# A change to a kernel

A Trainium2 kernel in raw Bass. Each change is traced through the code before it is run; then its result is given, and at the end why.

## The inputs

From the reference program:

~~~python
D_MODEL = 1024
BATCH = 1
SEQ = 512
DEPTH = 1
CTX_LEN = 256
GRID_W = 64
EPS = 1e-6
HEAD_DIM = 64
ROPE_THETA = 10000.0
ATT_HEADS = 8
ATT_KV_HEADS = 2
ATT_GROUP = ATT_HEADS // ATT_KV_HEADS
WINDOW = 128
ATT_BLOCK = 128
ATT_Q_W = ATT_HEADS * HEAD_DIM
ATT_KV_W = ATT_KV_HEADS * HEAD_DIM
SSM_HEADS = 8
SSM_HEAD_DIM = 64
SSM_INNER = SSM_HEADS * SSM_HEAD_DIM
SSM_GROUPS = 2
SSM_STATE = 64
SSM_CONV = 3
SSM_CHUNK = 128
SSM_BC_W = SSM_GROUPS * SSM_STATE
SSM_XBC_W = SSM_INNER + 2 * SSM_BC_W
DT_MIN = 0.001
DT_MAX = 0.1
FNET_GROUPS = 8
FNET_GROUP_DIM = 64
FNET_WIDTH = FNET_GROUPS * FNET_GROUP_DIM
SCONV_WIDTH = 512
SCONV_K = 3
N_BRANCHES = 4
BRANCH_W = 512
IN_SIZES = (ATT_Q_W, ATT_KV_W, ATT_KV_W, SSM_INNER, SSM_XBC_W, 2 * SSM_HEADS, FNET_WIDTH, 3 * SCONV_WIDTH)
IN_PROJ_W = sum(IN_SIZES)
N_EXPERTS = 32
N_EXPERT_GROUPS = 8
EXPERTS_PER_GROUP = N_EXPERTS // N_EXPERT_GROUPS
TOP_K = 2
D_EXPERT = 512
EXPERT_BLOCK = 128
~~~

The reference program's inputs, by name, type and shape:

~~~text
x: float32 [1, 512, 1024]
c: float32 [1, 1024]
ctx: float32 [1, 256, 1024]
c_ctx: float32 [1024]
norm1_w: float32 [1, 1024]
norm2_w: float32 [1, 1024]
w_ada: float32 [1, 1024, 6144]
b_ada: float32 [1, 6144]
w_in: float32 [1, 1024, 4112]
attn_sink: float32 [1, 8]
ssm_conv_w: float32 [1, 3, 768]
ssm_conv_b: float32 [1, 768]
ssm_dt_bias: float32 [1, 2, 8]
ssm_a_log: float32 [1, 2, 8]
ssm_d: float32 [1, 8]
ssm_norm_w: float32 [1, 512]
sconv_w: float32 [1, 3, 512]
w_gate: float32 [1, 1024, 4096]
b_gate: float32 [1, 4096]
w_branch: float32 [1, 4, 512, 1024]
w_o: float32 [1, 1024, 1024]
w_router: float32 [1024, 32]
router_bias: float32 [32]
moe_w1: float32 [1, 32, 1024, 512]
moe_w3: float32 [1, 32, 1024, 512]
moe_w2: float32 [1, 32, 512, 1024]
final_norm_w: float32 [1024]
~~~

## The kernel

This version passes the check below. Parts that the changes do not touch are left out, as marked.

~~~python
from contextlib import ExitStack
import numpy as np
import concourse.bass as bass
from concourse import mybir
F32 = mybir.dt.float32
FR = mybir.dt.float32r
I32 = mybir.dt.int32
U32 = mybir.dt.uint32
ALU = mybir.AluOpType
ACT = mybir.ActivationFunctionType
AX = mybir.AxisListType
P = 128
D, KD = 1024, 8
S, NCH = 512, 4
SC, NCC = 256, 2
EPS = 1e-6
NEG = -1.0e30
HD = 64
NE, NG, EPG = 32, 8, 4
BLK = 128
MAXU = 2 * S // BLK + NE - 1
SLOTS = 3
UNIT = 4096
TILE = 1024
RING, HI_RING = 5, 3
ROUNDS = MAXU // SLOTS
HALF = BLK // 2
NTAB = 2 * (MAXU + 3)
C_ID, C_LE, C_GE, C_LT, C_GT, C_ONE, C_PERM, C_BD, C_MASK = 0, 128, 256, 384, 512, 640, 768, 896, 1152
C_N = C_MASK + 7 * 128
Q_G1, Q_G2, Q_GF, Q_BADA, Q_BG, Q_CW, Q_CB, Q_SW, Q_SN, Q_C, Q_EPS, Q_EPS4, Q_ZERO, Q_IOTA, Q_DUMP, Q_DST = (
    0, 8, 16, 24, 72, 104, 122, 128, 140, 144, 160, 161, 162, 163, 164, 165)
Q_N = 173
R_DTB, R_ALOG, R_D, R_SINK, R_RB, R_IE, R_IG, R_IB, R_IH = 0, 16, 32, 40, 48, 80, 112, 120, 248
R_N = 376
MIX_ORDER = (3, 2, 0, 1)
def timeline():
# ... lines 38 to 40 left out
    def tile(*jobs):
        nonlocal t, macc
        t += [*jobs, ("macc", macc)]
        if macc > 4 and macc % 4 == 1:
            t += [("mod", macc // 4)]
        macc += 1
# ... lines 47 to 57 left out
        tile(("bg", m))
    for i in range(4):
        tile(("zk", i))
    t += [("macc", 31)] + [("z", c) for c in range(NCH)]
    t += [("xtr", c) for c in (4, 5, 0, 1, 2, 3)] + [("btr", 0), ("btr", 1), ("mod", 8)]
    att_step = 0
    def attention():
        nonlocal att_step
        h, att_step = att_step, att_step + 1
        return ([("S", h)] * (h < 32) + [("T", h - 2)] * (2 <= h < 34) + [("O", h - 3)] * (3 <= h < 35))
    t += [("V", 0), ("V", 1), ("F", 0)] + attention() + [("V", 2), ("F", 1)] + attention()
    t += [("V", 3), ("F", 2)] + attention() + [("F", 3)] + attention()
    ssm = [("st", d, k) for k in range(5) for d in range(2)]
    for c in range(NCH):
        for g in range(2):
            ssm += [("G", c, g), ("seg", c, g, 0), ("seg", c, g, 1), ("yoff", c, g), ("y", c, g)]
    ssm += [("ynorm",)] + [None] * 3 + [("ytr", c) for c in range(NCH)]
    point = 0
    def side():
        nonlocal point
        point += 1
        if point % 2 == 1 and att_step < 35:
            return attention()
        if ssm and (point % 2 == 0 or point % 4 == 3 or len(ssm) < 5):
            return [x for x in [ssm.pop(0)] if x]
        return []
# ... lines 84 to 93 left out
def tile_of(s):
    k = s[0]
    if k in ("xbc", "xbcc"):
        return "xbc", s[1]
    if k in ("k", "kc", "v", "vc"):
        return (k[0],)
    if k in ("fu", "q", "cg", "sx", "bg", "zk", "gate", "wo", "macc"):
        return s
    if k == "proj":
        return "branch", s[1], s[2] // 2
    return None
def is_split(x):
    return x[0] not in ("v", "macc", "branch")
def tile_order():
    steps, order, first, last = timeline(), [], {}, {}
# ... lines 109 to 125 left out
def bank_plan(steps):
    used, plan, rot = {}, {}, 0
# ... lines 128 to 132 left out
        elif k in ("gate", "proj", "O"):
            b = ("gate", "proj", "O").index(k)
        elif k in ("S", "srow"):
# ... lines 136 to 140 left out
        elif k in ("V", "T"):
            b = 5
        elif k in ("xtr", "btr", "F", "ytr"):
            b = 3 + s[1] % 2 * 4
        elif k in ("G", "y") and s[1] >= 2:
# ... lines 146 to 150 left out
        elif k in ("ssqc", "rtt"):
# ... lines 152 to 154 left out
        elif k in ("ynorm", "macc", "zk", "rtk"):
# ... lines 156 to 161 left out
            b = 7
        elif k == "cnt":
            b = 2
        elif k == "tab":
            b = 2
        else:
            b = 7
        used[b] = used.get(b, 0) + 1
        plan[s] = (b, used[b])
    return plan
def head(h):
    blk, g, j = h // 8, (h // 4) % 2, h % 4
    if blk == 0:
        return blk, g, j, [0, 1, 4, 5], 3 * P
    keys = [4, 5] + [c for c in (blk - 1, blk, blk + 1) if c < NCH]
    return blk, g, j, keys, 0
def hd_index(h):
    return h // 4 % 2 * 4 + h % 4
def chunk_cols(c):
    return c * P if c < NCH else S + 2 + (c - NCH) * P
class Tally:
    def __init__(self, eng):
        self.eng, self.count, self.last = eng, {}, None
    def __call__(self, sem, value=None):
        n = self.count.get(sem.name, 0) + 1 if value is None else value
        self.count[sem.name] = n
        self.last = (sem, n)
        return sem, 1
    def settle(self):
        if self.last:
            self.eng.wait_ge(*self.last)
            self.last = None
def build(nc, xT, ctxT, adaw, stream, consts, cossin, dft, cols, rows, wdt, wrt, wa, wb, w2, h2d, ybuf, outT):
    ctx = ExitStack()
    BASE = 16512
    def at(name, off, shape, dt=F32):
        return nc.alloc_sbuf_tensor_at(name, shape, dt, offset=BASE + off)
# ... lines 199 to 215 left out
    sq = at("sq", 49152, [P, 12, S])
    ropet = at("ropet", 65536, [P, 4, S])
    V = at("V", 65536, [P, 2, NCH * 256])
    E = at("E", 65536, [P, 2, S])
    Am = at("Am", 65536 + 4096, [P, 2, S])
    pads = at("pads", 73728, [P, 2, 772])
    acc = at("acc", 73728 + 6176, [P, 2, 772])
    th = at("th", 73728 + 12352, [P, 2, 772])
    sc = at("sc", 73728, [P, 3, 640])
    PT = at("PT", 73728 + 7680, [P, 640])
    gth = at("gth", 73728 + 10240, [P, S])
    xdd = at("xdd", 73728 + 12288, [P, S])
    ytmp = at("ytmp", 73728 + 14336, [P, 3, 256])
    amx = at("amx", 73728 + 17408, [P, 32, 8])
    xbcT = at("xbcT", 92288, [P, 6, 770])
    prevS = at("prevS", 92288, [P, 2, NCH, 256])
    tmpS = at("tmpS", 92288 + 8192, [P, 2, 256])
    Gm = at("Gm", 92288 + 10240, [P, 2, P])
    uT = at("uT", 110784, [P, NCH, S])
    attT = at("attT", 118976, [P, 4, S])
    qT = at("qT", 127168, [P, 4, S])
    dts = at("dts", 127168, [P, 8, 96])
    ssmT = at("ssmT", 127168, [P, 4, S])
    kT = at("kT", 135360, [P, S])
    kcT = at("kcT", 137408, [P, SC])
    vt = at("vt", 138432, [P, 6, P])
# ... lines 242 to 247 left out
    H = at("H", 177344, [P, KD, S])
    CT = at("CT", 193728, [P, C_N])
    o = 193728 + C_N * 4
    def up(n):
        return (n + 31) // 32 * 32
    QC = at("QC", o, [P, Q_N]); o += up(Q_N * 4)
    RW = at("RW", o, [P, R_N]); o += up(R_N * 4)
    WDT = at("WDT", o, [P, KD, 16]); o += up(512)
    rsx = at("rsx", o, [P, S]); macc = [at("macc0", o, [P, S]), at("macc1", 170176, [P, S])]; mtmp = at("mtmp", o, [P, S]); o += up(2048)
    rsc = at("rsc", o, [P, SC]); o += up(1024)
    mods = at("mods", o, [P, 48, 2]); o += up(384)
    A1 = at("A1", o, [P, KD, 2]); o += up(64)
    half = at("half", o, [P, 56]); o += up(224)
    sil = at("sil", o, [P, 16]); o += up(64)
    dtv = at("dtv", o, [P, 6, 16]); o += up(384)
    dta = at("dta", o, [P, 6, 16]); o += up(384)
    ea = at("ea", o, [P, 16]); o += up(64)
    dec = at("dec", o, [P, 6, 48]); o += up(1152)
    wdd = at("wdd", o, [P, 6, 16]); o += up(384)
    cds = at("cds", o, [P, 6, 2, 4]); o += up(192)
    sqw = at("sqw", o, [P, 1]); o += 32
    yst = at("yst", o, [P, 12]); o += up(64)
    assert o <= 229368 - BASE, o
    ering = at("ering", 0, [P, SLOTS, 3, UNIT])
    sqs = at("sqs", 32768, [P, KD, S])
    hA = at("hA", 81920, [P, KD, S])
    dg = at("dg", 73728, [P, KD, P])
    srow = at("srow", 77824, [P, D])
    h2t = at("h2t", 114688, [P, NCH, D])
    m0 = SLOTS * 3 * UNIT * 4
    WR = at("WR", m0, [P, KD, NE]); m0 += 1024
    swk = at("swk", m0, [P, KD, NE]); g16 = at("g16", m0, [P, 4, NCH, 16]); m0 += 1024
# ... lines 280 to 316 left out
    psum = ctx.enter_context(nc.psum_tensor("psum", [P, 8, 512], F32))
    def bk(b, n=1):
        return psum[:, b:b + n, :].rearrange("p b n -> p (b n)")
    steps = timeline()
    plan = bank_plan(steps)
    full = [ctx.enter_context(nc.semaphore(f"bank_full{i}")) for i in range(8)]
    empty = [ctx.enter_context(nc.semaphore(f"bank_read{i}")) for i in range(8)]
    def sem(name):
        return ctx.enter_context(nc.semaphore(name))
# ... lines 326 to 333 left out
    dve_c, act_c, pool_c = sem("dve_chain"), sem("act_chain"), sem("pool_chain")
# ... lines 335 to 339 left out
    smax_ready, exp_done, prob_ready = sem("smax_ready"), sem("exp_done"), sem("prob_ready")
# ... lines 341 to 369 left out
    def place(x):
        return ada_ring[:, raw_index[x] % 2, :] if x[0] == "macc" else ring[:, raw_index[x] % RING, :]
    def hi_place(x):
        return ring_hi[:, split_index[x] % HI_RING, :]
    def lo_place(x):
        return ring_lo[:, raw_index[x] % RING, :]
    def arrived(eng, x):
        n = 2 if x[0] == "macc" else RING
        i = raw_index[x]
        eng.wait_ge((ada_tile if x[0] == "macc" else tile_in)[i % n], 16 * (i // n + 1))
    def released(eng, x):
        s = last_use[x]
        if s[0] == "macc":
            eng.wait_ge(macc_ready, s[1] + 1)
        elif s[0] == "zk" and s[1] < 3:
            eng.wait_ge(zk_done, s[1] + 1)
        else:
            job_full(eng, ("z", 3) if s[0] == "zk" else s)
    def job_full(eng, s):
        b, n = plan[s]
        eng.wait_ge(full[b], n)
    def job_read(eng, s):
        b, n = plan[s]
        eng.wait_ge(empty[b], n)
    def claim(eng, s):
        b, n = plan[s]
        if n > 1:
            eng.wait_ge(empty[b], n - 1)
        return b
# ... lines 399 to 459 left out
        for h, last in enumerate((n, nh)):
# ... lines 461 to 470 left out
    def _(pe):
        def mm(out, lhsT, rhs, start, stop):
            return nc.tensor.matmul(out, lhsT, rhs, start=start, stop=stop)
        ID = CT[:, C_ID:C_ID + P]
        def three(out, w_hi, w_lo, h_hi, h_lo, start, stop):
            mm(out, w_hi, h_hi, start, False)
            mm(out, w_hi, h_lo, False, False)
            return mm(out, w_lo, h_hi, False, stop)
        def to_columns(u):
            job_read(pe, ("mr", u))
            if u == 0:
                pe.wait_ge(const_in, 16)
            for j in range(4):
                o = (4 * u + j) * 2
                ins = mm(bk(0)[:, o:o + 2], modrow[:, u, j * P:j * P + P], CT[0:2, C_ID:C_ID + 2], True, True)
            return ins
        def split_there(x):
            pe.wait_ge(hi_ready, split_index[x] + 1)
            pe.wait_ge(lo_ready, split_index[x] + 1)
        def project(s, cols, x, ctx_side):
            b = claim(pe, s)
            hi, lo = hi_place(x), lo_place(x)
            h_hi, h_lo = (hchi, hclo) if ctx_side else (Hhi, Hlo)
            for k in range(KD):
                ins = three(bk(b)[:, 0:cols], hi[:, k * P:k * P + P], lo[:, k * P:k * P + P], h_hi[:, k, :], h_lo[:, k, :],
                            k == 0, k == KD - 1)
            return ins.then_inc(full[b], 1)
        for s in steps:
# ... lines 499 to 580 left out
            elif k0 == "rot":
                b = claim(pe, s)
                job_read(pe, ("k",) if s[1] == 0 else ("q", s[1] - 1))
                mm(bk(b), CT[:, C_PERM:C_PERM + P], ropet[:, s[1] % 2, :], True, True).then_inc(full[b], 1)
            elif k0 == "dec":
                b = claim(pe, s)
# ... lines 587 to 637 left out
            elif k0 == "G":
# ... lines 639 to 641 left out
                mm(bk(b)[:, 0:P], xbcT[g * 64:g * 64 + 64, 4, o:o + P], xbcT[g * 64:g * 64 + 64, 5, o:o + P],
                   True, True).then_inc(full[b], 1)
            elif k0 == "seg":
                c, g, d = s[1:]
                b = claim(pe, s)
                pe.wait_ge(am_ready, 2 * (2 * c + g) + d + 1)
                m = C_GT if d == 0 else C_LT
                mm(bk(b), CT[:, m:m + P], Am[:, d, :], True, True).then_inc(full[b], 1)
            elif k0 == "yoff":
                c, g = s[1:]
# ... lines 652 to 667 left out
                ins.then_inc(full[b], 1)
            elif k0 == "ytr":
                b = claim(pe, s)
                c = s[1]
                pe.wait_ge(ynorm_done, c + 1)
                for m in range(4):
                    ins = nc.tensor.transpose(bk(b)[:, m * P:m * P + P], zs[:, c, m * P:m * P + P], ID)
                ins.then_inc(full[b], 1)
            elif k0 == "S":
                blk, g, j, keys, _ = head(s[1])
                b = claim(pe, s)
                if s[1] == 0:
                    pe.wait_ge(rope_ready, 5)
                    job_read(pe, ("kc",))
                rows_ = slice(g * 64, g * 64 + 64)
                for i, c in enumerate(keys):
                    rhs = kT[rows_, c * P:c * P + P] if c < NCH else kcT[rows_, (c - NCH) * P:(c - NCH) * P + P]
                    ins = mm(bk(b, 2)[:, i * P:i * P + P], qT[rows_, j, blk * P:blk * P + P], rhs, True, True)
                ins.then_inc(full[b], 1)
            elif k0 == "T":
                h = s[1]
                b = claim(pe, s)
                pe.wait_ge(prob_ready, h + 1)
                for i in range(len(head(h)[3])):
                    ins = nc.tensor.transpose(bk(b, 2)[:, i * P:i * P + P], sc[:, h % 3, i * P:i * P + P], ID)
                ins.then_inc(full[b], 1)
            elif k0 == "O":
                h = s[1]
                blk, g, j, keys, _ = head(h)
                b = claim(pe, s)
                job_read(pe, ("T", h))
                if h == 0:
                    job_read(pe, ("vc",))
                for i, c in enumerate(keys):
                    ins = mm(bk(b)[g * 64:g * 64 + 64, 0:P], vt[:, c, g * 64:g * 64 + 64], PT[:, i * P:i * P + P],
                             i == 0, i == len(keys) - 1)
                ins.then_inc(full[b], 1)
            elif k0 == "gate":
                split_there(s)
                project(s, S, s, False)
            elif k0 == "proj":
                n, d = s[1:]
                b = claim(pe, s)
                if d == 0:
                    job_read(pe, {3: ("bg", 3), 2: ("F", 3), 0: ("O", 31), 1: ("ytr", 3)}[n])
                if d % 2 == 0:
                    arrived(pe, tile_of(s))
                src = {3: scT, 2: uT, 0: attT, 1: ssmT}[n]
                for k in range(4):
                    o = k * 256 + d % 2 * P
                    ins = mm(bk(b), place(tile_of(s))[:, o:o + P], src[:, k, :], k == 0, k == 3)
                ins.then_inc(full[b], 1)
            elif k0 == "wo":
                d = s[1]
# ... lines 722 to 780 left out
            elif k0 == "bexp":
                b = claim(pe, s)
                pe.wait_ge(bex_ready, 1)
                mm(bk(b)[0:1, 0:P], bec[:, 0:1], ID, True, True).then_inc(full[b], 1)
            elif k0 == "tab":
                b = claim(pe, s)
# ... lines 787 to 790 left out
        XT, HB, AT, YB = [bk(0), bk(1)], [bk(2), bk(3)], [bk(4), bk(5)], [bk(6), bk(7)]
        def tokens_in(h, count):
            pe.wait_ge(xr_in[h], 16 * count)
            for q in range(4):
                ins = nc.tensor.transpose(XT[h][:, q * P:q * P + P], xr[h][:, q * P:q * P + P], ID)
            ins.then_inc(xt_full[h], 1)
        def up_and_gate(h, j, count, arrived_at):
            pe.wait_ge(xs_ready[h], count)
            for k in range(KD):
                if k % 4 == 0:
                    pe.wait_ge(w_in[j][k // 4], arrived_at)
                o = k % 4 * P + k // 4 * HALF
                for c in range(2):
                    w = (k % 4 * 2 + c) * S
                    ins = mm(HB[h][c * HALF:c * HALF + HALF, :], xs_[h][:, o:o + HALF], ering[:, j, k // 4, w:w + S],
                             k == 0, k == KD - 1)
            ins.then_inc(h_full[h], 1)
        def act_turn(h, count):
            pe.wait_ge(act_ready[h], count)
            for q in range(2):
                ins = nc.tensor.transpose(AT[h][:, q * P:q * P + P], sg[h][:, q * P:q * P + P], ID)
            ins.then_inc(at_full[h], 1)
# ... lines 813 to 866 left out
    def _(act):
        t = Tally(act)
        def A(out, in_, f, **kw):
            return nc.scalar.activation(out, in_, f, **kw)
# ... lines 871 to 879 left out
        def split_hi(i):
            x = split_tiles[i]
            arrived(act, x)
            if i >= HI_RING:
                released(act, split_tiles[i - HI_RING])
            A(hi_place(x), place(x), ACT.Copy).then_inc(*t(hi_ready))
            t.settle()
        for s in steps:
# ... lines 888 to 891 left out
            if k0 in ("ssq", "ssqc"):
                b, _n = plan[s]
                job_full(act, s)
                n, out = (S, rsx) if k0 == "ssq" else (SC, rsc)
                A(out[:, :], bk(b)[:, 0:n], ACT.Sqrt, scale=1.0 / D, bias=QC[:, Q_EPS:Q_EPS + 1]).then_inc(*t(empty[b], plan[s][1]))
            elif k0 == "mr":
                b, _n = plan[s]
                job_full(act, s)
                A(modrow[:, s[1], :], bk(b)[0:2, :], ACT.Copy).then_inc(*t(empty[b], plan[s][1]))
            elif k0 == "dtr":
                b, _n = plan[s]
                job_full(act, s)
                o, n = (0, S) if s[1] == 0 else (S, SC)
                A(dtrow[:, o:o + n], bk(b)[0:16, 0:n], ACT.Copy).then_inc(*t(empty[b], plan[s][1]))
            elif s == ("mod", 0):
                for w, dst in enumerate((Hx, hcx)):
                    for k in range(KD):
                        act.wait_ge(hm_ready, w * KD + k + 1)
                        A(dst[:, k, :], dst[:, k, :], ACT.Identity, bias=mods[:, k, w:w + 1]).then_inc(*t(h_ready))
                act.wait_ge(h_ready, 2 * KD)
                for k in range(KD):
                    A(Hhi[:, k, :], Hx[:, k, :], ACT.Copy).then_inc(*t(hhi_ready))
                split_hi(0)
                for k in range(NCH):
                    A(hchi[:, 2 * k:2 * k + 2, :], hcx[:, 2 * k:2 * k + 2, :], ACT.Copy).then_inc(*t(hhi_ready))
                split_hi(1)
            elif k0 in ("xbc", "xbcc"):
# ... lines 919 to 925 left out
                if k0 == "xbc":
                    A(pads[:, m % 2, 1:1 + S], bk(b), ACT.Copy).then_inc(*t(empty[b], plan[s][1]))
                else:
                    A(pads[:, m % 2, S + 3:S + 3 + SC], bk(b)[:, 0:SC], ACT.Copy).then_inc(*t(empty[b], plan[s][1]))
                    for mm_ in ([m - 1] if m else []) + ([m] if m == 5 else []):
                        act.wait_ge(conv_done, mm_ + 1)
# ... lines 932 to 934 left out
            elif k0 in ("k", "q"):
# ... lines 936 to 938 left out
                if i >= 2:
                    act.wait_ge(rope_ready, i - 1)
                A(ropet[:, i % 2, :], bk(b), ACT.Copy).then_inc(*t(empty[b], plan[s][1]))
            elif k0 in ("kc", "v", "vc", "fu"):
                b, _n = plan[s]
# ... lines 944 to 946 left out
                n = SC if k0 in ("kc", "vc") else S
                A(out, bk(b)[:, 0:n], ACT.Copy).then_inc(*t(empty[b], plan[s][1]))
            elif k0 == "dt":
                act.wait_ge(dt_abs, 1)
                A(dts[:, 2, :], dts[:, 1, :], ACT.Exp, scale=-1.0).then_inc(*t(dt_exp))
            elif k0 == "dec":
                b, _n = plan[s]
                job_full(act, s)
                A(dec[:, :, :].rearrange("p a n -> p (a n)"), bk(b)[:, 0:288], ACT.Exp).then_inc(*t(empty[b], plan[s][1]))
            elif k0 == "cg":
                m = s[1]
# ... lines 958 to 961 left out
                else:
                    job_read(act, ("sx", m - 1))
                A(th[:, 0, 0:S], bk(b), ACT.Copy).then_inc(*t(empty[b], plan[s][1]))
            elif k0 == "z":
                c = s[1]
# ... lines 967 to 973 left out
            elif k0 in ("xtr", "btr"):
                b, _n = plan[s]
                job_full(act, s)
                if k0 == "xtr":
                    A(xs[:, s[1], :], bk(b), ACT.Copy).then_inc(*t(empty[b], plan[s][1]))
                else:
                    A(btm[:, 3 * s[1]:3 * s[1] + 3, :].rearrange("p a n -> p (a n)"), bk(b)[:, 0:384],
                      ACT.Copy).then_inc(*t(empty[b], plan[s][1]))
            elif k0 == "V":
                ft = s[1]
                b, _n = plan[s]
                job_full(act, s)
                if ft == 0:
                    act.wait_ge(rope_ready, 5)
                if ft >= 2:
                    job_full(act, ("F", ft - 2))
                A(V[:, ft % 2, :], bk(b, 2), ACT.Copy).then_inc(*t(empty[b], plan[s][1]))
            elif k0 == "S":
                h = s[1]
                W = len(head(h)[3]) * P
                act.wait_ge(smax_ready, h + 1)
                A(sc[:, h % 3, 0:W], sc[:, h % 3, 0:W], ACT.Exp, bias=amx[:, h, 1:2],
                  accum_out=amx[:, h, 2:3]).then_inc(*t(exp_done))
                A(amx[:, h, 3:4], RW[:, R_SINK + hd_index(h):R_SINK + hd_index(h) + 1], ACT.Exp,
                  bias=amx[:, h, 1:2]).then_inc(*t(exp_done))
            elif k0 == "T":
                h = s[1]
                b, _n = plan[s]
                W = len(head(h)[3]) * P
                job_full(act, s)
                if h == 0:
                    job_read(act, ("z", 3))
                else:
                    job_full(act, ("O", h - 1))
                A(PT[:, 0:W], bk(b, 2)[:, 0:W], ACT.Copy).then_inc(*t(empty[b], plan[s][1]))
            elif k0 == "seg":
                c, g, d = s[1:]
                b, _n = plan[s]
                job_full(act, s)
                if 2 * c + g == 0:
                    job_full(act, ("F", 3))
                else:
                    job_full(act, ("y", (2 * c + g - 1) // 2, (2 * c + g - 1) % 2))
                A(E[:, d, :], bk(b), ACT.Exp).then_inc(*t(empty[b], plan[s][1]))
            elif k0 == "ynorm":
                act.wait_ge(y_done, 8)
                for c in range(NCH):
                    t.settle()
                    A(E[:, 0, :], zs[:, c, :], ACT.Square, accum_out=yst[:, c:c + 1]).then_inc(*t(ysq_done))
                act.wait_ge(ysq_done, NCH)
                A(yst[:, 4:8], yst[:, 0:4], ACT.Sqrt, scale=1.0 / S, bias=QC[:, Q_EPS4:Q_EPS4 + 1]).then_inc(*t(ystd))
            elif k0 == "gate":
                n, d = s[1:]
# ... lines 1027 to 1031 left out
                else:
                    job_read(act, ("z", 3))
                    act.wait_ge(half_ready, 1)
                A(gth[:, :], bk(b), ACT.Tanh, scale=0.5, bias=half[:, n * 8 + d:n * 8 + d + 1]).then_inc(*t(empty[b], plan[s][1]))
            elif k0 == "proj" and s[1] == MIX_ORDER[-1]:
                k = s[2]
                act.wait_ge(merge_done, 3 * KD + k + 1)
                A(mhi[:, k, :], merged[:, k, :], ACT.Copy).then_inc(*t(mhi_ready))
            elif k0 == "wo":
                d = s[1]
                job_read(act, s)
                A(sqs[:, d, :], H[:, d, :], ACT.Square).then_inc(*t(sq2_ready))
                A(hA[:, d, :], H[:, d, :], ACT.Copy, scale=A1[:, d, 1:2]).then_inc(*t(ha_ready))
            elif k0 == "srow":
                b, _n = plan[s]
                job_full(act, s)
                A(srow[:, :], bk(b, 2), ACT.Copy).then_inc(*t(empty[b], plan[s][1]))
            elif k0 == "ssq2":
                b, _n = plan[s]
                job_full(act, s)
                A(rst[:, 0, :], bk(b)[:, 0:8].rearrange("p (c t) -> p c t", t=2)[:, :, 0], ACT.Sqrt, scale=1.0 / D,
                  bias=QC[:, Q_EPS:Q_EPS + 1]).then_inc(*t(empty[b], plan[s][1]))
            elif k0 == "h2tr":
                b, _n = plan[s]
                job_full(act, s)
                act.wait_ge(rst_ready, 1)
                A(h2t[:, s[1], :], bk(b, 2), ACT.Copy, scale=rst[:, 1, s[1]:s[1] + 1]).then_inc(*t(empty[b], plan[s][1]))
            elif k0 == "rt":
                b, _n = plan[s]
                job_full(act, s)
                A(lgT[:, :], bk(b)[0:NE, :], ACT.Copy).then_inc(*t(empty[b], plan[s][1]))
            elif k0 == "rtt":
                act.wait_ge(lg_ready, 1)
                A(w32[:, :, :], lg[:, :, :], ACT.Exp, scale=-1.0).then_inc(*t(rexp))
        HB, AT, YB = [bk(2), bk(3)], [bk(4), bk(5)], [bk(6), bk(7)]
        def sigma(h, count):
            act.wait_ge(h_full[h], count)
            A(sg[h][:, :], HB[h][:, 0:S // 2], ACT.Sigmoid).then_inc(sig_ready[h], 1)
        def act_columns(h, count):
            act.wait_ge(at_full[h], count)
            A(at_[h][:, :], AT[h][:, 0:S // 2], ACT.Copy).then_inc(at_ready[h], 1)
        def rows_out(h, count, full_at):
            act.wait_ge(y_full[h], full_at)
            act.wait_ge(y_left[h], count)
            A(ysb[h][:, :], YB[h], ACT.Copy).then_inc(y_read[h], 1)
        for h in range(2):
            act.sem_inc(y_read[h], 1)
# ... lines 1079 to 1098 left out
        act.wait_ge(ssq3_full, 1)
        A(rs2[:, :], bk(2), ACT.Sqrt, scale=1.0 / D, bias=QC[:, Q_EPS:Q_EPS + 1]).then_inc(std3, 1)
    @block.vector
    def _(v):
        t = Tally(v)
        V_ = nc.vector
        def link(ins):
            ins.then_inc(*t(dve_c))
            t.settle()
        def TT(out, a, b, op):
            return V_.tensor_tensor(out, a, b, op)
# ... lines 1110 to 1115 left out
        def merge_lo(k):
            v.wait_ge(mhi_ready, k + 1)
            TT(mlo[:, k, :], merged[:, k, :], mhi[:, k, :].bitcast(F32), ALU.subtract).then_inc(*t(mlo_ready))
        def split_lo(i):
            x = split_tiles[i]
            v.wait_ge(hi_ready, i + 1)
            TT(lo_place(x), place(x), hi_place(x).bitcast(F32), ALU.subtract).then_inc(*t(lo_ready))
            t.settle()
        def conv(x, w, a, n):
            link(V_.scalar_tensor_tensor(a, x[:, 1:1 + n], w[1], a, ALU.mult, ALU.add))
            return V_.scalar_tensor_tensor(a, x[:, 2:2 + n], w[2], a, ALU.mult, ALU.add)
        def xbc_finish(m):
            v.wait_ge(tanh_done, m + 1)
            V_.scalar_tensor_tensor(xbcT[:, m, :], th[:, m % 2, 0:770], 1.0, acc[:, m % 2, 0:770], ALU.add,
                                    ALU.mult).then_inc(*t(xbc_ready))
        def norm_probs(h):
            W = len(head(h)[3]) * P
            v.wait_ge(exp_done, 2 * h + 2)
            link(TT(amx[:, h, 4:5], amx[:, h, 2:3], amx[:, h, 3:4], ALU.add))
            link(V_.reciprocal(amx[:, h, 5:6], amx[:, h, 4:5]))
            V_.tensor_scalar(sc[:, h % 3, 0:W], sc[:, h % 3, 0:W], amx[:, h, 5:6], None, ALU.mult).then_inc(*t(prob_ready))
        def hb(ap, n):
            return ap.unsqueeze(2).to_broadcast([P, ap.shape[1], n])
        for first, last in ((0, KD), (KD, KD + NCH)):
# ... lines 1140 to 1147 left out
        for s in steps:
# ... lines 1149 to 1224 left out
            elif k0 == "dt":
                job_full(v, s)
                T_ = [dts[:, i, :] for i in range(8)]
                x3 = dts[:, 0, :].rearrange("p (c n) -> p c n", n=16)
                TT(x3, bk(b)[:, 0:96].rearrange("p (c n) -> p c n", n=16),
                   RW[:, R_DTB:R_DTB + 16].unsqueeze(1).to_broadcast([P, 6, 16]), ALU.add).then_inc(*t(empty[b], plan[s][1]))
                job_read(v, s)
                V_.scalar_tensor_tensor(T_[1], T_[0], -1.0, T_[0], ALU.mult, ALU.max).then_inc(*t(dt_abs))
                v.wait_ge(dt_exp, 1)
                link(V_.tensor_scalar(T_[3], T_[2], 2.0, None, ALU.add))
# ... lines 1235 to 1255 left out
            elif k0 == "rot":
# ... lines 1257 to 1261 left out
                job_read(v, s)
                TT(kT[:, :] if i == 0 else qT[:, i - 1, :], ropet[:, 2, :], ropet[:, 3, :], ALU.add).then_inc(*t(rope_ready))
            elif k0 == "sx":
                m = s[1]
# ... lines 1266 to 1278 left out
                TT(scT[:, m, :], bk(b), acc[:, m % 2, 0:S], ALU.mult).then_inc(*t(empty[b], plan[s][1]))
            elif k0 == "z":
                c = s[1]
                v.wait_ge(z_tanh, c + 1)
                V_.scalar_tensor_tensor(zs[:, c, :], th[:, 0, 0:S], 1.0, bk(b), ALU.add, ALU.mult).then_inc(*t(empty[b], plan[s][1]))
            elif k0 == "F":
                job_full(v, s)
                V_.tensor_copy(uT[:, s[1], :], bk(b)).then_inc(*t(empty[b], plan[s][1]))
            elif k0 == "S":
                h = s[1]
                keys, mo = head(h)[3:]
                W = len(keys) * P
                job_full(v, s)
                if h >= 3:
                    job_full(v, ("T", h - 3))
                V_.scalar_tensor_tensor(sc[:, h % 3, 0:W], bk(b, 2)[:, 0:W], HD ** -0.5,
                                        CT[:, C_MASK + mo:C_MASK + mo + W], ALU.mult, ALU.add).then_inc(*t(empty[b], plan[s][1]))
                job_read(v, s)
                link(V_.tensor_reduce(amx[:, h, 0:1], sc[:, h % 3, 0:W], AX.X, ALU.max))
                V_.tensor_scalar(amx[:, h, 1:2], amx[:, h, 0:1], RW[:, R_SINK + hd_index(h):R_SINK + hd_index(h) + 1],
                                 -1.0, ALU.max, ALU.mult).then_inc(*t(smax_ready))
                if h >= 1:
                    norm_probs(h - 1)
            elif k0 == "T":
                if s[1] == 30:
                    norm_probs(31)
            elif k0 == "O":
                h = s[1]
                blk, g, j = head(h)[:3]
                r = slice(g * 64, g * 64 + 64)
                job_full(v, s)
                V_.tensor_copy(attT[r, j, blk * P:blk * P + P], bk(b)[r, 0:P]).then_inc(*t(empty[b], plan[s][1]))
            elif k0 == "st":
                d, k = s[1:]
                c = st_chunk[d][k]
                if s == ("st", 0, 0):
                    job_full(v, ("xtr", 3))
                    v.wait_ge(cds_ready, 4)
                dst = tmpS[:, d, :] if k == 0 else prevS[:, d, st_chunk[d][k + 1], :]
                job_full(v, s)
                if k == 0:
# ... lines 1320 to 1326 left out
            elif k0 == "G":
# ... lines 1328 to 1330 left out
                else:
                    TT(Gm[:, 0, :], bk(b)[:, 0:P], CT[:, C_LE:C_LE + P], ALU.mult).then_inc(*t(gm_ready))
                TT(Gm[:, 1, :], bk(b)[:, 0:P], CT[:, C_GE:C_GE + P], ALU.mult).then_inc(*t(empty[b], plan[s][1]))
            elif k0 == "seg":
                c, g, d = s[1:]
# ... lines 1336 to 1339 left out
            elif k0 == "yoff":
# ... lines 1341 to 1344 left out
                TT(y4, bk(b).rearrange("p (d h n) -> p d h n", d=2, h=4),
                   e4.unsqueeze(3).to_broadcast([P, 2, 4, HD]), ALU.mult).then_inc(*t(empty[b], plan[s][1]))
            elif k0 == "y":
                c, g = s[1:]
# ... lines 1349 to 1383 left out
            elif k0 == "wo":
# ... lines 1385 to 1394 left out
                for k in ([d - 1] if d > 1 else []) + ([d] if d == KD - 1 else []):
                    v.wait_ge(sq2_ready, k + 1)
                    ins = TT(sqs[:, 0, :], sqs[:, 0, :], sqs[:, k, :], ALU.add)
                    ins.then_inc(*t(sum2_ready if k == KD - 1 else dve_c))
                    t.settle()
            elif k0 == "rtt":
# ... lines 1401 to 1404 left out
                V_.tensor_scalar(lg[:, :, :].rearrange("p c n -> p (c n)"), lg[:, :, :].rearrange("p c n -> p (c n)"),
                                 -87.0, None, ALU.max).then_inc(*t(lg_ready))
                v.wait_ge(rexp, 1)
                link(V_.tensor_scalar(w32[:, :, :], w32[:, :, :], 1.0, None, ALU.add))
# ... lines 1409 to 1420 left out
                def first_max(out, x, iota, tmp, sm):
                    n = x.shape[2]
                    link(V_.tensor_reduce(sm, x, AX.X, ALU.max))
                    link(TT(tmp, x, sm.unsqueeze(2).to_broadcast([P, NCH, n]), ALU.is_equal))
                    link(V_.scalar_tensor_tensor(tmp, tmp, -1000.0, iota.unsqueeze(1).to_broadcast([P, NCH, n]),
                                                 ALU.mult, ALU.add))
                    link(V_.tensor_reduce(sm, tmp, AX.X, ALU.min))
                    link(TT(out, tmp, sm.unsqueeze(2).to_broadcast([P, NCH, n]), ALU.is_equal))
# ... lines 1429 to 1432 left out
                def flat(x):
                    return x.rearrange("p c g -> p (c g)").unsqueeze(2).to_broadcast([P, NCH * 8, 4])
# ... lines 1435 to 1447 left out
            elif k0 == "cnt":
                job_full(v, s)
                C = cnt
# ... lines 1451 to 1465 left out
                def each(x):
                    return x.unsqueeze(1).to_broadcast([P, NCH, NE])
# ... lines 1468 to 1495 left out
        XT, HB = [bk(0), bk(1)], [bk(2), bk(3)]
        def token_columns(h, count):
            v.wait_ge(xt_full[h], count)
            V_.tensor_copy(xs_[h][:, :], XT[h]).then_inc(xs_ready[h], 1)
        def silu_times(h, count):
            v.wait_ge(sig_ready[h], count)
            TT(sg[h][:, :], sg[h][:, :], HB[h][:, 0:S // 2], ALU.mult).then_inc(a1_done[h], 1)
            v.wait_ge(a1_done[h], count)
            TT(sg[h][:, :], sg[h][:, :], HB[h][:, S // 2:S], ALU.mult).then_inc(act_ready[h], 1)
# ... lines 1505 to 1537 left out
    def _(g_):
        t = Tally(g_)
        G_ = nc.gpsimd
        def hb(ap, n):
            return ap.unsqueeze(2).to_broadcast([P, ap.shape[1], n])
# ... lines 1543 to 1587 left out
        def gather(h, col, count):
            G_.tensor_copy(idx[:, h:h + 1], tabt[:, col]).then_inc(idx_ready[h], 1)
            g_.wait_ge(idx_ready[h], count)
            g_.sem_inc(idx_used, 1)
            G_.indirect_dma_start(out=xr[h][:, :], out_offset=None, in_=token_half,
                                  in_offset=bass.IndirectOffsetOnAxis(ap=idx[:, h:h + 1], axis=0),
                                  bounds_check=2 * S - 1, oob_is_err=False).then_inc(xr_in[h], 16)
        def scatter(h, col, count):
            G_.tensor_copy(idx[:, 2 + h:3 + h], tabd[:, col]).then_inc(idx_ready[2 + h], 1)
            g_.wait_ge(idx_ready[2 + h], count)
            g_.wait_ge(y_read[h], count + 1)
            g_.sem_inc(idx_used, 1)
            G_.indirect_dma_start(out=row_half, in_=ysb[h][:, :], in_offset=None,
                                  out_offset=bass.IndirectOffsetOnAxis(ap=idx[:, 2 + h:3 + h], axis=0),
                                  bounds_check=4 * S - 1, oob_is_err=False).then_inc(y_out[h], 16)
            g_.wait_ge(y_out[h], 16 * count)
            g_.sem_inc(y_left[h], 1)
# ... lines 1605 to 1659 left out
def kernel(**inputs):
# ... lines 1661 to 1665 left out
    def chan(x, n):
        return x.reshape(n, P, -1).transpose(1, 0, 2)
# ... lines 1668 to 1675 left out
    def units(w):
        n = w.shape[1] // S
        return w.reshape(KD, P, n, S).transpose(2, 1, 0, 3).reshape(n, P, UNIT)
# ... lines 1679 to 1694 left out
        elif kind in ("bg", "cg", "sx"):
# ... lines 1696 to 1700 left out
    def col(x):
        return x.reshape(-1, P).T
# ... lines 1703 to 1708 left out
        _np.zeros((P, 1), _np.float32), _np.arange(P, dtype=_np.float32)[:, None],
# ... lines 1710 to 1719 left out
    ins = {"xT": xT, "ctxT": ctxT, "adaw": ada[:4], "stream": stream, "consts": consts, "cossin": cossin, "dft": dft, "cols": cols,
           "rows": rows, "wdt": chan(dt, KD), "wrt": chan(a["w_router"], KD), "wa": w13[:, 0], "wb": w13[:, 1], "w2": w2}
    ins = {"in_" + k: _np.ascontiguousarray(v) for k, v in ins.items()}
    nc = _bacc.Bacc("TRN2", target_bir_lowering=False, num_devices=1)
    aps = {k[3:]: nc.dram_tensor(k, list(v.shape), _mybir.dt.from_np(v.dtype), kind="ExternalInput").ap()
           for k, v in ins.items()}
    aps["ybuf"] = nc.dram_tensor("expert_rows", [2 * S, D], _mybir.dt.float32, kind="Internal").ap()
    aps["h2d"] = nc.dram_tensor("token_rows", [S, D], _mybir.dt.float32, kind="Internal").ap()
    aps["outT"] = nc.dram_tensor("outT", [P, KD, S], _mybir.dt.float32, kind="ExternalOutput").ap()
# ... lines 1729 to 1733 left out
~~~

## The check

Each version is built for the chip and then run in the instruction-level simulator with its race detector on. The run must end, and the outputs must be finite and agree with the reference within bounds. A version can fail by a data race, a semaphore race, a deadlock, NaN or inf, wrong values, a read of memory that it has not written, or a refusal by the build. The simulator fills memory that was never written with NaN and refuses most reads of bytes that still belong to an earlier tile.

## Change 1, to the kernel above

~~~diff
--- before.py
+++ after.py
@@ -64,7 +64,8 @@
     def attention():
         nonlocal att_step
         h, att_step = att_step, att_step + 1
-        return ([("S", h)] * (h < 32) + [("T", h - 2)] * (2 <= h < 34) + [("O", h - 3)] * (3 <= h < 35))
+        even = h % 2 == 0
+        return ([("O", h // 2 - 2)] * (even and h >= 4) + [("T", h - 2)] * (2 <= h < 34) + [("S", h // 2)] * (even and h < 32))
     t += [("V", 0), ("V", 1), ("F", 0)] + attention() + [("V", 2), ("F", 1)] + attention()
     t += [("V", 3), ("F", 2)] + attention() + [("F", 3)] + attention()
     ssm = [("st", d, k) for k in range(5) for d in range(2)]
@@ -168,15 +169,18 @@
             b = 7
         used[b] = used.get(b, 0) + 1
         plan[s] = (b, used[b])
+        if k == "S" and len(head(2 * s[1])[3]) > 4:
+            used[2] = used.get(2, 0) + 1
+            plan["S5", s[1]] = (2, used[2])
     return plan
 def head(h):
-    blk, g, j = h // 8, (h // 4) % 2, h % 4
+    blk, g, j = h // 8, h % 2, h // 2 % 4
     if blk == 0:
         return blk, g, j, [0, 1, 4, 5], 3 * P
     keys = [4, 5] + [c for c in (blk - 1, blk, blk + 1) if c < NCH]
     return blk, g, j, keys, 0
 def hd_index(h):
-    return h // 4 % 2 * 4 + h % 4
+    return h % 2 * 4 + h // 2 % 4
 def chunk_cols(c):
     return c * P if c < NCH else S + 2 + (c - NCH) * P
 class Tally:
@@ -222,7 +226,6 @@
     acc = at("acc", 73728 + 6176, [P, 2, 772])
     th = at("th", 73728 + 12352, [P, 2, 772])
     sc = at("sc", 73728, [P, 3, 640])
-    PT = at("PT", 73728 + 7680, [P, 640])
     gth = at("gth", 73728 + 10240, [P, S])
     xdd = at("xdd", 73728 + 12288, [P, S])
     ytmp = at("ytmp", 73728 + 14336, [P, 3, 256])
@@ -254,7 +257,6 @@
     RW = at("RW", o, [P, R_N]); o += up(R_N * 4)
     WDT = at("WDT", o, [P, KD, 16]); o += up(512)
     rsx = at("rsx", o, [P, S]); macc = [at("macc0", o, [P, S]), at("macc1", 170176, [P, S])]; mtmp = at("mtmp", o, [P, S]); o += up(2048)
-    rsc = at("rsc", o, [P, SC]); o += up(1024)
     mods = at("mods", o, [P, 48, 2]); o += up(384)
     A1 = at("A1", o, [P, KD, 2]); o += up(64)
     half = at("half", o, [P, 56]); o += up(224)
@@ -267,6 +269,8 @@
     cds = at("cds", o, [P, 6, 2, 4]); o += up(192)
     sqw = at("sqw", o, [P, 1]); o += 32
     yst = at("yst", o, [P, 12]); o += up(64)
+    rsc = at("rsc", o, [P, SC])
+    PT = [at("PT0", 73728 + 7680, [P, 640]), at("PT1", o, [P, 640])]; o += 2560
     assert o <= 229368 - BASE, o
     ering = at("ering", 0, [P, SLOTS, 3, UNIT])
     sqs = at("sqs", 32768, [P, KD, S])
@@ -674,33 +678,45 @@
                     ins = nc.tensor.transpose(bk(b)[:, m * P:m * P + P], zs[:, c, m * P:m * P + P], ID)
                 ins.then_inc(full[b], 1)
             elif k0 == "S":
-                blk, g, j, keys, _ = head(s[1])
-                b = claim(pe, s)
-                if s[1] == 0:
+                p = s[1]
+                blk, _g, j, keys, _ = head(2 * p)
+                claim(pe, s)
+                if p == 0:
                     pe.wait_ge(rope_ready, 5)
                     job_read(pe, ("kc",))
-                rows_ = slice(g * 64, g * 64 + 64)
                 for i, c in enumerate(keys):
-                    rhs = kT[rows_, c * P:c * P + P] if c < NCH else kcT[rows_, (c - NCH) * P:(c - NCH) * P + P]
-                    ins = mm(bk(b, 2)[:, i * P:i * P + P], qT[rows_, j, blk * P:blk * P + P], rhs, True, True)
-                ins.then_inc(full[b], 1)
+                    if i == 4:
+                        claim(pe, ("S5", p))
+                        job_read(pe, ("T", 2 * p - 2))
+                    for g in range(2):
+                        r = slice(g * 64, g * 64 + 64)
+                        rhs = kT[r, c * P:c * P + P] if c < NCH else kcT[r, (c - NCH) * P:(c - NCH) * P + P]
+                        out = bk(3 + g)[:, i * P:i * P + P] if i < 4 else bk(2 + 4 * g)[:, P:2 * P]
+                        ins = mm(out, qT[r, j, blk * P:blk * P + P], rhs, True, True)
+                    if i == 3:
+                        ins.then_inc(full[plan[s][0]], 1)
+                    if i == 4:
+                        ins.then_inc(full[plan["S5", p][0]], 1)
             elif k0 == "T":
                 h = s[1]
                 b = claim(pe, s)
                 pe.wait_ge(prob_ready, h + 1)
+                if h % 2 and ("S5", (h + 1) // 2) in plan:
+                    job_read(pe, ("S5", (h + 1) // 2))
                 for i in range(len(head(h)[3])):
                     ins = nc.tensor.transpose(bk(b, 2)[:, i * P:i * P + P], sc[:, h % 3, i * P:i * P + P], ID)
                 ins.then_inc(full[b], 1)
             elif k0 == "O":
-                h = s[1]
-                blk, g, j, keys, _ = head(h)
-                b = claim(pe, s)
-                job_read(pe, ("T", h))
-                if h == 0:
+                p = s[1]
+                keys = head(2 * p)[3]
+                b = claim(pe, s)
+                job_read(pe, ("T", 2 * p + 1))
+                if p == 0:
                     job_read(pe, ("vc",))
                 for i, c in enumerate(keys):
-                    ins = mm(bk(b)[g * 64:g * 64 + 64, 0:P], vt[:, c, g * 64:g * 64 + 64], PT[:, i * P:i * P + P],
-                             i == 0, i == len(keys) - 1)
+                    for g in range(2):
+                        ins = mm(bk(b)[g * 64:g * 64 + 64, 0:P], vt[:, c, g * 64:g * 64 + 64], PT[g][:, i * P:i * P + P],
+                                 i == 0, i == len(keys) - 1)
                 ins.then_inc(full[b], 1)
             elif k0 == "gate":
                 split_there(s)
@@ -709,7 +725,7 @@
                 n, d = s[1:]
                 b = claim(pe, s)
                 if d == 0:
-                    job_read(pe, {3: ("bg", 3), 2: ("F", 3), 0: ("O", 31), 1: ("ytr", 3)}[n])
+                    job_read(pe, {3: ("bg", 3), 2: ("F", 3), 0: ("O", 15), 1: ("ytr", 3)}[n])
                 if d % 2 == 0:
                     arrived(pe, tile_of(s))
                 src = {3: scT, 2: uT, 0: attT, 1: ssmT}[n]
@@ -989,23 +1005,24 @@
                     job_full(act, ("F", ft - 2))
                 A(V[:, ft % 2, :], bk(b, 2), ACT.Copy).then_inc(*t(empty[b], plan[s][1]))
             elif k0 == "S":
-                h = s[1]
-                W = len(head(h)[3]) * P
-                act.wait_ge(smax_ready, h + 1)
-                A(sc[:, h % 3, 0:W], sc[:, h % 3, 0:W], ACT.Exp, bias=amx[:, h, 1:2],
-                  accum_out=amx[:, h, 2:3]).then_inc(*t(exp_done))
-                A(amx[:, h, 3:4], RW[:, R_SINK + hd_index(h):R_SINK + hd_index(h) + 1], ACT.Exp,
-                  bias=amx[:, h, 1:2]).then_inc(*t(exp_done))
+                for h in (2 * s[1], 2 * s[1] + 1):
+                    t.settle()
+                    W = len(head(h)[3]) * P
+                    act.wait_ge(smax_ready, h + 1)
+                    A(sc[:, h % 3, 0:W], sc[:, h % 3, 0:W], ACT.Exp, bias=amx[:, h, 1:2],
+                      accum_out=amx[:, h, 2:3]).then_inc(*t(exp_done))
+                    A(amx[:, h, 3:4], RW[:, R_SINK + hd_index(h):R_SINK + hd_index(h) + 1], ACT.Exp,
+                      bias=amx[:, h, 1:2]).then_inc(*t(exp_done))
             elif k0 == "T":
                 h = s[1]
                 b, _n = plan[s]
                 W = len(head(h)[3]) * P
                 job_full(act, s)
-                if h == 0:
+                if h < 2:
                     job_read(act, ("z", 3))
                 else:
-                    job_full(act, ("O", h - 1))
-                A(PT[:, 0:W], bk(b, 2)[:, 0:W], ACT.Copy).then_inc(*t(empty[b], plan[s][1]))
+                    job_full(act, ("O", h // 2 - 1))
+                A(PT[h % 2][:, 0:W], bk(b, 2)[:, 0:W], ACT.Copy).then_inc(*t(empty[b], plan[s][1]))
             elif k0 == "seg":
                 c, g, d = s[1:]
                 b, _n = plan[s]
@@ -1285,29 +1302,38 @@
                 job_full(v, s)
                 V_.tensor_copy(uT[:, s[1], :], bk(b)).then_inc(*t(empty[b], plan[s][1]))
             elif k0 == "S":
+                p = s[1]
+                keys, mo = head(2 * p)[3:]
+                W = len(keys) * P
+                job_full(v, s)
+                for g in range(2):
+                    h = 2 * p + g
+                    if h >= 3:
+                        job_full(v, ("T", h - 3))
+                    ins = V_.scalar_tensor_tensor(sc[:, h % 3, 0:S], bk(3 + g), HD ** -0.5, CT[:, C_MASK + mo:C_MASK + mo + S],
+                                                  ALU.mult, ALU.add)
+                    ins.then_inc(*(t(empty[b], plan[s][1]) if g else t(dve_c)))
+                    t.settle()
+                    if W > S:
+                        b5, n5 = plan["S5", p]
+                        job_full(v, ("S5", p))
+                        ins = V_.scalar_tensor_tensor(sc[:, h % 3, S:W], bk(2 + 4 * g)[:, P:2 * P], HD ** -0.5,
+                                                      CT[:, C_MASK + mo + S:C_MASK + mo + W], ALU.mult, ALU.add)
+                        ins.then_inc(*(t(empty[b5], n5) if g else t(dve_c)))
+                        t.settle()
+                    link(V_.tensor_reduce(amx[:, h, 0:1], sc[:, h % 3, 0:W], AX.X, ALU.max))
+                    V_.tensor_scalar(amx[:, h, 1:2], amx[:, h, 0:1], RW[:, R_SINK + hd_index(h):R_SINK + hd_index(h) + 1],
+                                     -1.0, ALU.max, ALU.mult).then_inc(*t(smax_ready))
+                    t.settle()
+            elif k0 == "T":
                 h = s[1]
-                keys, mo = head(h)[3:]
-                W = len(keys) * P
-                job_full(v, s)
-                if h >= 3:
-                    job_full(v, ("T", h - 3))
-                V_.scalar_tensor_tensor(sc[:, h % 3, 0:W], bk(b, 2)[:, 0:W], HD ** -0.5,
-                                        CT[:, C_MASK + mo:C_MASK + mo + W], ALU.mult, ALU.add).then_inc(*t(empty[b], plan[s][1]))
-                job_read(v, s)
-                link(V_.tensor_reduce(amx[:, h, 0:1], sc[:, h % 3, 0:W], AX.X, ALU.max))
-                V_.tensor_scalar(amx[:, h, 1:2], amx[:, h, 0:1], RW[:, R_SINK + hd_index(h):R_SINK + hd_index(h) + 1],
-                                 -1.0, ALU.max, ALU.mult).then_inc(*t(smax_ready))
-                if h >= 1:
-                    norm_probs(h - 1)
-            elif k0 == "T":
-                if s[1] == 30:
-                    norm_probs(31)
+                for q in ([0, 1] if h == 0 else [h + 1, h + 2] if h % 2 and h < 31 else []):
+                    norm_probs(q)
+                    t.settle()
             elif k0 == "O":
-                h = s[1]
-                blk, g, j = head(h)[:3]
-                r = slice(g * 64, g * 64 + 64)
-                job_full(v, s)
-                V_.tensor_copy(attT[r, j, blk * P:blk * P + P], bk(b)[r, 0:P]).then_inc(*t(empty[b], plan[s][1]))
+                blk, _g, j = head(2 * s[1])[:3]
+                job_full(v, s)
+                V_.tensor_copy(attT[:, j, blk * P:blk * P + P], bk(b)[:, 0:P]).then_inc(*t(empty[b], plan[s][1]))
             elif k0 == "st":
                 d, k = s[1:]
                 c = st_chunk[d][k]
~~~

### Trace

1. The hunks, in order.
 - `attention()`: `S` and `O` now count head pairs 0..15; `T` still counts heads 0..31.
 - `bank_plan`: an extra key `("S5", p)` on bank 2 for pairs with five key blocks.
 - `head`, `hd_index`: g = h%2, j = h//2%4.
 - Allocation: `PT` becomes two tiles; `PT1` and `rsc` share the end of the `o` area.
 - PE `S`: group g into bank 3+g, fifth block into bank 2 or 6. PE `T`: an added wait. PE `O`: both groups. `proj`: waits for `("O", 15)`.
 - ACT: two heads' exps per `S`, `PT[h % 2]`. DVE: two groups per `S`, `norm_probs` moved to `T`, 128-partition `O` copy.

2. Schedule by hand. Call 0: S0. Call 1: empty. Call 2: T0, S1. Call 3: T1. Call 4: O0, T2, S2. Call 2p: O(p-2), T(2p-2), S(p). Call 2p+1: T(2p-1). Call 30: O13, T28, S15. Call 32: O14, T30. Call 33: T31. Call 34: O15. Every job appears once within 35 calls, so `att_step < 35` still fits. `("O", 15)` takes the place of O31 in call 34.

3. Head mapping. Pair p gives blk p//4, j p%4, g 0 and 1, and `hd_index` = 4g+j, the old index of that (g, j). Keys depend on blk alone, so both heads of a pair share them. Blk 0 has 4 keys, blks 1 and 2 have 5, blk 3 has 4. S5 exists for p = 4..11. Mask: mo+640 at mo=0 and 384+512 at blk 0 both lie within 7*128 = 896.

4. Space, since the limit is near. CT ends at 193728+8192 = 201920; QC 704 gives 202624; RW 1504, 204128; WDT 512, 204640; rsx 2048, 206688; mods 384, 207072; A1 64, 207136; half 224, 207360; sil 64, 207424; dtv and dta 768, 208192; ea 64, 208256; dec 1152, 209408; wdd 384, 209792; cds 192, 209984; sqw 32, 210016; yst 64, 210080; PT1 2560, 212640. The assert allows 229368-16512 = 212856. It fits by 216 bytes.

5. Does PT1 overwrite a live `rsc`? `rsc` belongs to the context norm, before the projections. PT1's first write is ACT at T1, behind `if h < 2: job_read(act, ("z", 3))` and behind probabilities computed from `kcT`, which comes from the normalised context. That chain closes it.

6. PT reuse. ACT at T(2p) and T(2p+1) waits for O(p-1) full through `("O", h // 2 - 1)`. O(p-1) read both tiles, and PE issues it in call 2p+2, ahead of T(2p). O(p) waits for T(2p+1) read, and ACT's ordered counts on `empty[5]` imply T(2p) too. Both tiles are written to width W before O reads W columns.

7. Banks 3 and 4. Lines choosing the bank for `S` are partly left out; the old pair `bk(b, 2)` and the new `bk(3 + g)` agree only for b = 3, which the passing layout leaves free beside T on 5-6. The full increment sits on i=3, g=1; the Trainium skill states matmuls complete in program order, so g=0 is covered. DVE reads bank 3, settles, then reads bank 4 and increments `empty`. The next claim therefore covers both.

8. Is bank 4 newly used where another job holds it? Four-key heads formerly stayed in bank 3. Before S0, `claim` waits for F0's read on DVE, which follows every earlier DVE read; F0 in turn needs ACT's V0 copy, after earlier ACT reads. During attention, old five-key heads used bank 4 in calls 8..23, beside `st` jobs and a complete G/seg/yoff/y round with only semaphore 3. Those kinds thus appear to live elsewhere. G and y for c≥2 switch bank, but 30 SSM pops (10 st, 20 for c=0,1) precede call 34, so they start after O15. The exact branch is left out; nothing printed conflicts.

9. Row tiles. The Trainium skill says writes from different row tiles of one tiling mode into one bank × quadrant collide when nothing orders them. Each K=64 matmul for g=0 goes to bank 3 or 2, for g=1 to bank 4 or 6. The pair never shares a bank.

10. S5 at p=4 and p=11. Bank 2 order is O(p-2), S5(p), O(p-1). `claim(pe, ("S5", p))` waits for DVE's O(p-2) read. Bank 6 columns 128:256 are guarded by `job_read(pe, ("T", 2 * p - 2))`. Then T(2p-1) waits `job_read(pe, ("S5", (h + 1) // 2))`, which is p: T7 for S5(4), T21 for S5(11). DVE increments `empty[2]` only after g=1's bank 6 read, g=0's bank 2 read having settled. ACT and DVE never touch bank 6 at once.

11. Written bits. O interleaves two groups in bank 2, on partitions 0-63 and 64-127. The zero region is per quadrant, so g=1's start leaves g=0's sum alone. S5 starts and stops in one matmul while no O group is open.

12. `sc` slots. DVE writing h waits for T(h-3): h=2p needs T(2p-3), h=2p+1 needs T(2p-2), both ahead of S(p) on PE. For p=1, h=3 waits for T0; h=2 has a fresh slot. S0 now also writes slot 1, over `pads`; its convolution reads are DVE's own, earlier and settled.

13. Could the new waits form a cycle? DVE T0 normalises 0 and 1; T1 gives 2,3; T3 gives 4,5; T29 gives 30,31, after S15 in call 30. PE T(2p-2) needs the norm done at DVE T(2p-3), and T0's norm is in its own step, where DVE waits only for ACT's S0. ACT's S0 needs only DVE's S0. S5's T(2p-2) read and T(2p-1)'s S5 read both point backwards. No cycle.

14. Counts: `smax_ready` h+1, `exp_done` 2h+2 and `prob_ready` h+1 rise in head order from one engine each, with settles between. The link before the max covers the fifth block as well. `amx` columns stay separate per head.

15. `O` copy: bank 2 columns 0:128, all partitions, into `attT[:, j, blk]`; both halves were written by PE before full. Operands are one PSUM source and an SBUF output, legal for DVE.

16. Weighing: no fault is found. The riskiest new access is S5's share of bank 6 beside T, closed by the `job_read` on T(2p-2) and the one on S5 in odd T. Residual risk is bank 4 in the left-out plan lines. The forecast is a pass.

Verdict before the run: it passes the check (chance of passing: 88 in 100).

### Result

The version passed the check. It also gave the right result on a Trainium2 chip.

## Why change 1 passed

A near version failed with a data race:

~~~text
PsumBankConflict: PSUM bank conflict (core 0): PE WRITE(psum) and the earlier DVE READ(psum) both use PSUM bank 2, partitions 0-31, and nothing orders them: the earlier instruction is DVE instruction #308 and engine PE is only synchronized with DVE instructions through #301.
Prior Instruction I-6670 : DVE TensorCopy wait:S[bank_full2]>=17 out=[dt.float32@attT_87_set+1024:[[2048, 128], [1, 128]]] in=[dt.float32@psum_set+1024:[[4096, 128], [1, 128]]]  update:S[bank_read2]++1
[cut]
~~~

From that version to this one:

~~~diff
--- before.py
+++ after.py
@@ -170,4 +170,7 @@
         used[b] = used.get(b, 0) + 1
         plan[s] = (b, used[b])
+        if k == "S" and len(head(2 * s[1])[3]) > 4:
+            used[2] = used.get(2, 0) + 1
+            plan["S5", s[1]] = (2, used[2])
     return plan
 def head(h):
@@ -683,14 +686,22 @@
                     job_read(pe, ("kc",))
                 for i, c in enumerate(keys):
+                    if i == 4:
+                        claim(pe, ("S5", p))
+                        job_read(pe, ("T", 2 * p - 2))
                     for g in range(2):
                         r = slice(g * 64, g * 64 + 64)
                         rhs = kT[r, c * P:c * P + P] if c < NCH else kcT[r, (c - NCH) * P:(c - NCH) * P + P]
-                        out = bk(3 + g)[:, i * P:i * P + P] if i < 4 else bk(2)[:, P + g * P:2 * P + g * P]
+                        out = bk(3 + g)[:, i * P:i * P + P] if i < 4 else bk(2 + 4 * g)[:, P:2 * P]
                         ins = mm(out, qT[r, j, blk * P:blk * P + P], rhs, True, True)
-                ins.then_inc(full[plan[s][0]], 1)
+                    if i == 3:
+                        ins.then_inc(full[plan[s][0]], 1)
+                    if i == 4:
+                        ins.then_inc(full[plan["S5", p][0]], 1)
             elif k0 == "T":
                 h = s[1]
                 b = claim(pe, s)
                 pe.wait_ge(prob_ready, h + 1)
+                if h % 2 and ("S5", (h + 1) // 2) in plan:
+                    job_read(pe, ("S5", (h + 1) // 2))
                 for i in range(len(head(h)[3])):
                     ins = nc.tensor.transpose(bk(b, 2)[:, i * P:i * P + P], sc[:, h % 3, i * P:i * P + P], ID)
@@ -1300,15 +1311,15 @@
                     if h >= 3:
                         job_full(v, ("T", h - 3))
-                    last = V_.scalar_tensor_tensor(sc[:, h % 3, 0:S], bk(3 + g), HD ** -0.5, CT[:, C_MASK + mo:C_MASK + mo + S],
-                                                   ALU.mult, ALU.add)
+                    ins = V_.scalar_tensor_tensor(sc[:, h % 3, 0:S], bk(3 + g), HD ** -0.5, CT[:, C_MASK + mo:C_MASK + mo + S],
+                                                  ALU.mult, ALU.add)
+                    ins.then_inc(*(t(empty[b], plan[s][1]) if g else t(dve_c)))
+                    t.settle()
                     if W > S:
-                        link(last)
-                        last = V_.scalar_tensor_tensor(sc[:, h % 3, S:W], bk(2)[:, P + g * P:2 * P + g * P], HD ** -0.5,
-                                                       CT[:, C_MASK + mo + S:C_MASK + mo + W], ALU.mult, ALU.add)
-                    if g == 0:
-                        link(last)
-                    else:
-                        last.then_inc(*t(empty[b], plan[s][1]))
-                        job_read(v, s)
+                        b5, n5 = plan["S5", p]
+                        job_full(v, ("S5", p))
+                        ins = V_.scalar_tensor_tensor(sc[:, h % 3, S:W], bk(2 + 4 * g)[:, P:2 * P], HD ** -0.5,
+                                                      CT[:, C_MASK + mo + S:C_MASK + mo + W], ALU.mult, ALU.add)
+                        ins.then_inc(*(t(empty[b5], n5) if g else t(dve_c)))
+                        t.settle()
                     link(V_.tensor_reduce(amx[:, h, 0:1], sc[:, h % 3, 0:W], AX.X, ALU.max))
                     V_.tensor_scalar(amx[:, h, 1:2], amx[:, h, 0:1], RW[:, R_SINK + hd_index(h):R_SINK + hd_index(h) + 1],
~~~

The fragile spot is the fifth key block of pairs 4 to 11, whose g = 0 part shares bank 2 with `O`. PE runs `O(p-2)`, `T(2p-2)`, `S(p)`. `claim(pe, ("S5", p))` makes the fifth-block matmuls wait for the DVE copy of `O(p-2)`, because `plan["S5", s[1]] = (2, used[2])` counts the block as a use of bank 2.

The near version had neither line. Its `S(p)` claimed only its own bank, which proves DVE's read of `S(p-1)`. The `prob_ready` wait of `T(2p-2)` reaches only the norm at DVE's `T(2p-3)`. Both precede the `O(p-2)` copy on DVE. The message fits: DVE #308 is the copy into `attT`, and PE is synchronized only through #301. The PE instruction is cut off; it is likely the fifth-block matmul.

The same edit moved g = 1 from bank 2 to bank 6 with `bk(2 + 4 * g)`. By the Trainium skill (PSUM page), different row tiles of one tiling mode writing one bank × quadrant with nothing ordering them collide, so this removes a second hazard that the message does not show. Bank 6 is held by `job_read(pe, ("T", 2 * p - 2))` and, for the next `T`, by `job_read(pe, ("S5", (h + 1) // 2))`.

The deciding rule, from the message, is that two engines' accesses to one bank × quadrant must be ordered, here by a wait.

The trace in hindsight. The forecast was right. Step 10 decided it: it names the bank 2 order, the claim on DVE's `O(p-2)` read and both bank 6 waits; T7 and T21 recount correctly. Step 9 closes the row-tile risk. Step 4's 212640 against 212856 recounts, leaving 216 bytes.

Step 14 is false in "The link before the max covers the fifth block as well": no `link` stands before it. The scores finish through `t.settle()`, for g = 1 on `empty[b5]`; `link` wraps the `tensor_reduce` itself.

Steps 7 and 8 rested on left-out `bank_plan` lines for `S` in bank 3 and for who else uses bank 4; the pass, in the simulator and on the chip, settles that doubt for this schedule. Step 5's account of the last use of `rsc` also leaned on unprinted lines.

To carry over. When part of a job's PSUM output is moved into a bank that another job uses, check that its writer waits for the other engine's last read there, through a place of its own in that bank's count (here bank 2) or through waits on the other job (here bank 6). With two row tiles of one tiling mode, check also that they do not write the same bank × quadrant with nothing ordering them.
